# A change to a kernel

A Trainium2 kernel in Tile. Each change is traced through the code before it is run; then its result is given, and at the end why.

## The inputs

From the reference program:

~~~python
D_MODEL = 1024
BATCH = 1
SEQ = 256
DEPTH = 4
N_MIXERS = 3
BLOCK = 128
ROPE_THETA = 10000.0
NORM_EPS = 1e-6
A_HEADS = 8
A_HEAD_DIM = D_MODEL // (2 * A_HEADS)
A_V_DIM = 2 * A_HEAD_DIM
A_IN = 4 * A_HEADS * A_HEAD_DIM + A_HEADS * A_V_DIM
B_HEADS = 16
B_HEAD_DIM = D_MODEL // B_HEADS
B_IN = 3 * B_HEADS * B_HEAD_DIM
C_HEADS = 16
C_KV_HEADS = 2
C_GROUP = C_HEADS // C_KV_HEADS
C_HEAD_DIM = 64
WINDOW = 128
C_IN = (C_HEADS + 2 * C_KV_HEADS) * C_HEAD_DIM
ROPE_DIM = 64
FFN_HIDDEN = -(-8 * D_MODEL // (3 * 256)) * 256
N_A = (DEPTH + 2) // 3
N_B = (DEPTH + 1) // 3
N_C = DEPTH // 3
kernel_name = "hybrid_diff_stickbreak_swasink_trunk"
_drawn_inputs = setup_inputs
def setup_inputs(seed: int = 0) -> dict:
    key = jax.random.key(seed)
    ks = jax.random.split(key, 16)
    f32 = jnp.float32
    def dense(k, shape, fan_in):
        return jax.random.normal(k, shape, f32) * (fan_in ** -0.5)
    x = jax.random.normal(ks[0], (BATCH, SEQ, D_MODEL), f32)
    positions = jnp.broadcast_to(jnp.arange(SEQ, dtype=jnp.int32)[None, :], (BATCH, SEQ))
    norm_gains = 1.0 + 0.02 * jax.random.normal(ks[1], (DEPTH, 4, D_MODEL), f32)
    a_w_in = dense(ks[2], (N_A, D_MODEL, A_IN), D_MODEL)
    a_w_out = dense(ks[3], (N_A, A_HEADS * A_V_DIM, D_MODEL), A_HEADS * A_V_DIM)
    a_lambda = 0.1 * jax.random.normal(ks[4], (N_A, 4, A_HEAD_DIM), f32)
    a_subln = 1.0 + 0.02 * jax.random.normal(ks[5], (N_A, A_V_DIM), f32)
    b_w_in = dense(ks[6], (N_B, D_MODEL, B_IN), D_MODEL)
    b_w_out = dense(ks[7], (N_B, B_HEADS * B_HEAD_DIM, D_MODEL), B_HEADS * B_HEAD_DIM)
    c_w_in = dense(ks[8], (N_C, D_MODEL, C_IN), D_MODEL)
    c_w_out = dense(ks[9], (N_C, C_HEADS * C_HEAD_DIM, D_MODEL), C_HEADS * C_HEAD_DIM)
    c_sinks = 0.5 * jax.random.normal(ks[10], (N_C, C_HEADS), f32)
    ffn_w_gate = dense(ks[11], (DEPTH, D_MODEL, FFN_HIDDEN), D_MODEL)
    ffn_w_up = dense(ks[12], (DEPTH, D_MODEL, FFN_HIDDEN), D_MODEL)
    ffn_w_down = dense(ks[13], (DEPTH, FFN_HIDDEN, D_MODEL), FFN_HIDDEN)
    return {"x": x, "positions": positions, "norm_gains": norm_gains,
            "a_w_in": a_w_in, "a_w_out": a_w_out, "a_lambda": a_lambda, "a_subln": a_subln,
            "b_w_in": b_w_in, "b_w_out": b_w_out,
            "c_w_in": c_w_in, "c_w_out": c_w_out, "c_sinks": c_sinks,
            "ffn_w_gate": ffn_w_gate, "ffn_w_up": ffn_w_up, "ffn_w_down": ffn_w_down}
def setup_inputs(seed=0):
    import zlib
    import numpy as np
    out = dict(_drawn_inputs(seed))
    spreads = {}
    factors = {'c_sinks': 3.939}
    for name, (base, spread) in spreads.items():
        noise = np.random.default_rng([zlib.crc32(name.encode()), seed]).standard_normal(out[name].shape)
        drawn = base * np.exp(spread * noise) if base else spread * noise
        out[name] = __import__('jax').numpy.asarray(drawn.astype(out[name].dtype))
    for name, factor in factors.items():
        out[name] = (out[name] * factor).astype(out[name].dtype)
    return out
~~~

## The kernel

This version passes the check below.

~~~python
import math
from contextlib import ExitStack
import concourse.bass as bass
import concourse.tile as tile
from concourse import mybir
from concourse._compat import with_exitstack
from concourse.masks import make_identity
F32 = mybir.dt.float32
F32R = mybir.dt.float32r
BF16 = mybir.dt.bfloat16
I32 = mybir.dt.int32
U16 = mybir.dt.uint16
AF = mybir.ActivationFunctionType
ALU = mybir.AluOpType
AX = mybir.AxisListType
PSUM = bass.MemoryType.PSUM
P = 128
D = 1024
KT = D // P
DEPTH = 4
EPS = 1e-6
HIDDEN = 2816
NCH = HIDDEN // 256
NEG = -1.0e30
SCALE = 0.125
THETA = 10000.0
RING = 11
STAGE = 4
AHEAD = 3
LAG = 8
TMP = 8
STEPS = 4
WARM = 30
BANKS = {"tp": 1, "mm": 1, "acc": 2}
COLUMN_NS = 1.0 / 2.4
class Emitter:
    def __init__(self, load_dma, split, n_units, edges):
        self.t = 0.0
        self.load_dma, self.split, self.n, self.edges = load_dma, split, n_units, edges
        self.issued = self.loaded = 0
        self.pos = [0, 0]
        self.ring = {}
        self.events = set()
        self.limit = 0
        self.tasks = []
    def spawn(self, gen):
        self.tasks.append([self.t, gen, None])
    def set(self, key):
        self.events.add(key)
    def fetch(self, n):
        while self.issued < min(n, self.n):
            self.load_dma(self.issued)
            self.issued += 1
    def advance(self):
        free = self.pos[1] + RING
        while self.loaded < min((self.pos[0] + AHEAD if self.pos[0] else 2), free, self.limit):
            self.fetch(self.loaded + STAGE)
            self.ring[self.loaded] = self.split(self.loaded)
            self.loaded += 1
    def run_task(self, task):
        while True:
            try:
                what = task[1].send(None)
            except StopIteration:
                return False
            if what[0] == "d":
                task[0] = self.t + what[1]
                return True
            if what[0] == "e" and what[1] not in self.events:
                task[2] = what[1]
                return True
    def run_main(self, m):
        s = m["s"]
        value = None
        if m["want"] == "w":
            u = self.pos[s]
            value = self.ring[u]
            self.pos[s] += 1
            if s == 1:
                self.ring.pop(u)
            m["want"] = None
        try:
            what = m["gen"].send(value)
        except StopIteration:
            m["done"] = True
            return
        if what[0] == "d":
            m["ready"] = self.t + what[1]
            m["want"] = None
        elif what[0] == "e":
            m["want"] = what[1]
        else:
            m["want"] = "w"
    def can(self, m):
        if m["done"]:
            return False
        if m["want"] is None:
            return True
        if m["want"] == "w":
            s = m["s"]
            lag = self.pos[0] - self.pos[1]
            return self.pos[s] in self.ring and (lag < LAG if s == 0 else lag > 0)
        return m["want"] in self.events
    def run(self, gens):
        mains = [dict(s=s, gen=g, ready=0.0, want=None, done=False) for s, g in enumerate(gens)]
        while True:
            self.advance()
            ran = False
            for task in list(self.tasks):
                if task[2] is not None and task[2] in self.events:
                    task[2] = None
                if task[2] is None and task[0] <= self.t:
                    if not self.run_task(task):
                        self.tasks.remove(task)
                    ran = True
                    break
            if ran:
                continue
            behind = any(self.pos[1] < w <= self.pos[0] for w in self.edges)
            order = mains[::-1] if behind else mains
            if self.pos[1] == 0:
                order = sorted(order, key=lambda m: m["want"] is not None)
            for m in order:
                if self.can(m) and m["ready"] <= self.t:
                    self.run_main(m)
                    ran = True
                    break
            if ran:
                continue
            times = [x[0] for x in self.tasks if x[2] is None] + [m["ready"] for m in mains if self.can(m)]
            if not times:
                assert all(m["done"] for m in mains) and not self.tasks, "the emission is stuck"
                return
            self.t = max(self.t, min(times))
@with_exitstack
def trunk_kernel(ctx, tc, x, positions, norm_gains, a_w_in, a_w_out, a_lambda, a_subln, b_w_in, b_w_out,
                 c_w_in, c_w_out, c_sinks, w_gate, w_up, w_down, out, depth=DEPTH):
    nc = tc.nc
    cst = ctx.enter_context(tc.tile_pool(name="cst", bufs=1))
    ringp = ctx.enter_context(tc.tile_pool(name="ringp", bufs=RING))
    stagep = ctx.enter_context(tc.tile_pool(name="stagep", bufs=STAGE))
    wk = ctx.enter_context(tc.tile_pool(name="wk", bufs=2))
    sm = ctx.enter_context(tc.tile_pool(name="sm", bufs=2))
    ps = ctx.enter_context(tc.tile_pool(name="ps", bufs=1, space=PSUM))
    def bank(tag, s, shape, name):
        return ps.tile(shape, F32, tag=f"{tag}{s}", name=name, bufs=BANKS[tag])
    class Start:
        def __init__(self, engine):
            self.engine, self.on = engine, True
        def __getattr__(self, op):
            call = getattr(self.engine, op)
            def run(*args, **kw):
                i = call(*args, **kw)
                return tc.keep_in_program_order(i) if self.on else i
            return run
    act, dve, pool, pe = (Start(e) for e in (nc.scalar, nc.vector, nc.gpsimd, nc.tensor))
    units, edges = [], []
    def cols_unit(w, kt0, n_kt, c0, n):
        units.append([(0, n_kt * n, w[kt0 * P:(kt0 + n_kt) * P, c0:c0 + n].rearrange("(k p) n -> p k n", p=P), n_kt, n)])
    def chunk512(w, c0):
        for u in range(4):
            cols_unit(w, 2 * u, 2, c0, 512)
    def chunk256(w, c0):
        for u in range(2):
            cols_unit(w, 4 * u, 4, c0, 256)
    def rows_unit(w, kt):
        units.append([(0, 1024, w[kt * P:(kt + 1) * P, :].rearrange("(k p) n -> p k n", p=P), 1, 1024)])
    def gate_up(i, c):
        for u in range(4):
            rows = slice(2 * u * P, (2 * u + 2) * P)
            cols = slice(256 * c, 256 * c + 256)
            units.append([
                (j * 256, 512, w[i, rows, cols].rearrange("(k p) n -> p k n", p=P), 2, 256)
                for j, w in enumerate((w_gate, w_up))])
    def downs(c):
        return range(c - 1, c) if 0 < c < NCH - 2 else range(NCH - 3, NCH) if c == NCH - 1 else ()
    for i in range(depth):
        kind, inst = i % 3, i // 3
        if kind in (0, 1):
            w_in, w_out = (a_w_in[inst], a_w_out[inst]) if kind == 0 else (b_w_in[inst], b_w_out[inst])
            for g in range(2):
                for part in range(3):
                    chunk512(w_in, part * 1024 + 512 * g)
        else:
            w_in, w_out = c_w_in[inst], c_w_out[inst]
            chunk256(w_in, 1024)
            for g in range(4):
                chunk256(w_in, 256 * g)
        edges.append(len(units))
        for kt in range(KT):
            rows_unit(w_out, kt)
        for c in range(NCH):
            gate_up(i, c)
            for d in downs(c):
                for j in range(2):
                    rows_unit(w_down[i], 2 * d + j)
        edges.append(len(units))
    staged = {}
    def load_dma(u):
        t = stagep.tile([P, 1024], F32, tag="stage", name=f"stage_{u}")
        parts = units[u]
        if len(parts) == 1:
            _, _, src, n_kt, n = parts[0]
            nc.sync.dma_start(t.rearrange("p (k n) -> p k n", n=n), src)
        else:
            tv = t.rearrange("p (k g n) -> p k g n", g=2, n=256)
            for j, (_, _, src, _, _) in enumerate(parts):
                nc.sync.dma_start(tv[:, :, j, :], src)
        staged[u] = t
    def split(u):
        t = staged.pop(u)
        hi = ringp.tile([P, 1024], F32R, tag="hi", name=f"hi_{u}")
        lo = ringp.tile([P, 1024], F32R, tag="lo", name=f"lo_{u}")
        act.activation(hi, t, AF.Copy)
        dve.tensor_tensor(lo, t, hi.bitcast(F32), ALU.subtract)
        return hi, lo
    em = Emitter(load_dma, split, len(units), edges)
    zero = wk.tile([P, P], BF16, tag="t2k", name="zero", bufs=TMP)
    dve.memset(zero, 0.0)
    warm = bank("acc", 0, [P, P], "warm")
    for _ in range(WARM):
        nc.tensor.matmul(warm, zero, zero, start=True, stop=True)
    pos_i = sm.tile([P, 2], I32, name="pos_i", bufs=1)
    nc.scalar.dma_start(pos_i, positions.rearrange("b (s p) -> p (b s)", p=P))
    rows = wk.tile([P, P], F32, tag="t2k", name="rows", bufs=TMP)
    nc.scalar.dma_start(rows, norm_gains.rearrange("l n (k p) -> (l n k) p", p=P))
    xs = [cst.tile([P, D], F32, name=f"x_{s}") for s in range(2)]
    for h in range(2):
        nc.sync.dma_start(xs[0][:, 512 * h:512 * h + 512], x[0, 0:P, 512 * h:512 * h + 512])
    em.fetch(2)
    nc.sync.dma_start(xs[1], x[0, P:2 * P, :])
    subr = wk.tile([2, P], F32, tag="t2k", name="subr", bufs=TMP)
    lam_in = wk.tile([P, 2, 2, 2, 64], F32, tag="t2k", name="lam_in", bufs=TMP)
    nsink = sm.tile([P, 16], F32, name="nsink", bufs=1)
    nc.scalar.dma_start(subr, a_subln)
    nc.scalar.dma_start(lam_in, a_lambda.rearrange("i (a b) d -> (i a b d)", b=2).partition_broadcast(P))
    nc.scalar.dma_start(nsink, c_sinks[0].partition_broadcast(P))
    inv = sm.tile([P, 32], F32, name="inv", bufs=1)
    mhalf = sm.tile([P, 8], F32, name="mhalf", bufs=1)
    quarter = sm.tile([P, 1], F32, name="quarter", bufs=1)
    pool.memset(quarter, math.pi / 2)
    act.activation(sm.tile([P, 1], F32, tag="preload", name="preload", bufs=1), quarter, AF.Sin)
    for j in range(32):
        pool.memset(inv[:, j:j + 1], THETA ** (-2.0 * j / 64))
    pool.memset(mhalf, -0.5)
    ident = cst.tile([P, P], F32, name="ident")
    make_identity(nc, ident)
    identb = cst.tile([P, P], BF16, name="identb")
    pool.tensor_copy(identb, ident)
    masks = {n: cst.tile([P, P], BF16, name=f"mask_{n}") for n in ("causal", "strict", "before")}
    for n, op, sign in (("causal", ALU.is_ge, 1), ("strict", ALU.is_gt, 1), ("before", ALU.is_gt, -1)):
        m = masks[n]
        pool.memset(m, 0.0)
        pool.affine_select(out=m, in_=m, compare_op=op, fill=NEG, base=0, pattern=[[-sign, P]], channel_multiplier=sign)
    reset = cst.tile([P, 256], F32, name="reset")
    pool.memset(reset, 0.0)
    pool.memset(reset[:, 255:256], 1.0)
    tpg = bank("acc", 1, [P, P], "tp_gain")
    nc.tensor.transpose(tpg, rows, ident)
    gains = cst.tile([P, P], F32, name="gains")
    gsub = sm.tile([P, 2], F32, name="gsub", bufs=1)
    lam_init = [0.8 - 0.6 * math.exp(-0.3 * i) for i in (0, 3)]
    nlam = sm.tile([P, 2], F32, name="nlam", bufs=1)
    cosf = cst.tile([P, 2, 64], F32, name="cosf")
    sinf = cst.tile([P, 2, 64], F32, name="sinf")
    def tables():
        magic = 12582912.0
        posf = sm.tile([P, 2], F32, name="posf", bufs=1)
        r, k, kh, kl, c = (wk.tile([P, 64], F32, tag="t2k", name=f"rt_{n}", bufs=TMP) for n in ("r", "k", "kh", "kl", "c"))
        dve.tensor_copy(posf, pos_i)
        for s in range(2):
            dve.tensor_scalar(r[:, 32 * s:32 * s + 32], inv, posf[:, s:s + 1], None, ALU.mult)
        dve.tensor_scalar(k, r, 1.0 / (2 * math.pi), magic, ALU.mult, ALU.add)
        dve.tensor_scalar(k, k, -magic, None, ALU.add)
        dve.tensor_scalar(kh, k, 1.0 / 2048, magic, ALU.mult, ALU.add)
        dve.tensor_scalar(kh, kh, -magic, 2048.0, ALU.add, ALU.mult)
        yield
        dve.tensor_tensor(kl, k, kh, ALU.subtract)
        yield
        p0 = math.floor(2 * math.pi * 2.0 ** 9) / 2.0 ** 9
        p1 = math.floor((2 * math.pi - p0) * 2.0 ** 21) / 2.0 ** 21
        p2 = 2 * math.pi - p0 - p1
        for kk, pc in ((kh, p0), (kl, p0), (kh, p1), (kl, p1), (k, p2)):
            dve.scalar_tensor_tensor(r, kk, -pc, r, ALU.mult, ALU.add)
            yield
        lim = 3.1415925
        dve.tensor_scalar(r, r, lim, -lim, ALU.min, ALU.max)
        yield
        act.activation(c, r, AF.Abs)
        rv = r.rearrange("p (s n) -> p s n", s=2)
        cv = c.rearrange("p (s n) -> p s n", s=2)
        for h in range(2):
            act.activation(cosf[:, :, 32 * h:32 * h + 32], cv, AF.Sin, bias=quarter, scale=-1.0)
        act.activation(sinf[:, :, 0:32], rv, AF.Sin, scale=-1.0)
        act.activation(sinf[:, :, 32:64], rv, AF.Sin)
    def scalars():
        lsum = sm.tile([P, 4], F32, tag="lsum", name="lsum", bufs=1)
        lprod = wk.tile([P, 4, 64], F32, tag="t2k", name="lprod", bufs=TMP)
        lv = lam_in.rearrange("p i a b d -> p (i a) b d")
        pool.tensor_tensor(lprod, lv[:, :, 0, :], lv[:, :, 1, :], ALU.mult)
        dve.tensor_reduce(lsum, lprod, AX.X, ALU.add)
        act.activation(lsum, lsum, AF.Exp)
        for j in range(2):
            pool.tensor_scalar(nlam[:, j:j + 1], lsum[:, 2 * j + 1:2 * j + 2], lsum[:, 2 * j:2 * j + 1], -lam_init[j],
                                    ALU.subtract, ALU.add)
        pool.tensor_scalar(nsink, nsink, -1.0, None, ALU.mult)
        tps = bank("acc", 1, [P, 2], "tp_sub")
        nc.tensor.transpose(tps, subr, ident[:2, :2])
        for j in range(2):
            dve.tensor_scalar(gsub[:, j:j + 1], tps[:, j:j + 1], 1.0 - lam_init[j], None, ALU.mult)
    rope_tables = tables()
    next(rope_tables)
    dve.tensor_copy(gains, tpg)
    for _ in range(3):
        next(rope_tables)
    def mm(o, a, b, start, stop, f32=False):
        pe.matmul(o, a, b, start=start, stop=stop)
        n = 1
        for d in o.shape[1:]:
            n *= d
        em.t += n * COLUMN_NS * (4 if f32 else 1)
    def mm3(o, ah, al, bh, bl, first, last):
        mm(o, ah, bh, first, False)
        mm(o, ah, bl, False, False)
        mm(o, al, bh, False, last)
    def transpose(o, i):
        pe.transpose(o, i, ident)
        em.t += P * COLUMN_NS * 4
    def rstd_of(name, s, ss, more=EPS, extra=None):
        u = sm.tile([P, 1], F32, tag=f"u{s}", name=f"u_{name}")
        r = sm.tile([P, 1], F32, tag=f"r{s}", name=f"r_{name}", bufs=3)
        pool.tensor_scalar(u, ss, more, extra, ALU.add, *([ALU.add] if extra else []))
        pool.tensor_tensor(r, u, mhalf[:, 0:1], ALU.pow)
        return r
    def first_halves(s, tps, gs, th, tl, name):
        ys = []
        for half in range(2):
            y = wk.tile([P, 4, P], F32, tag="t2k", name=f"y_{name}_{half}", bufs=TMP)
            dve.tensor_tensor(y, tps[half], gs[half].unsqueeze(2).to_broadcast([P, 4, P]), ALU.mult)
            ys.append(y)
            if s == 0:
                next(rope_tables)
        for half in range(2):
            hs = slice(4 * half, 4 * half + 4)
            act.activation(th[:, hs, :], ys[half], AF.Copy)
            dve.tensor_tensor(tl[:, hs, :], ys[half], th[:, hs, :].bitcast(F32), ALU.subtract)
            if s == 0:
                for _ in rope_tables if half else range(2):
                    next(rope_tables, None)
                em.limit = half + 1
                em.advance()
        em.limit = len(units)
    def pre_norm(s, n, name):
        ss = sm.tile([P, 1], F32, tag=f"ss{s}", name=f"ss_{name}")
        th = wk.tile([P, KT, P], F32R, tag=f"xh{s}", name=f"xh_{name}", bufs=1)
        tl = wk.tile([P, KT, P], F32R, tag=f"xl{s}", name=f"xl_{name}", bufs=1)
        tps, gs = [], []
        for half in range(2):
            tp = bank(("tp", "mm")[half], s, [P, 4, P], f"tp_{name}_{half}")
            for j in range(4):
                kt = 4 * half + j
                transpose(tp[:, j, :], xs[s][:, kt * P:(kt + 1) * P])
            tps.append(tp)
            gs.append(gains[:, n * KT + 4 * half:n * KT + 4 * half + 4])
        if act.on:
            first_halves(s, tps, gs, th, tl, name)
        else:
            for half in range(2):
                for j in range(4):
                    act.activation(th[:, 4 * half + j, :], tps[half][:, j, :], AF.Copy, scale=gs[half][:, j:j + 1])
                for j in range(4):
                    kt = 4 * half + j
                    dve.scalar_tensor_tensor(tl[:, kt, :], tps[half][:, j, :], gs[half][:, j:j + 1], th[:, kt, :].bitcast(F32),
                                             ALU.mult, ALU.subtract)
        junk = wk.tile([P, D], BF16, tag="junk", name=f"junk_{name}", bufs=1)
        act.activation(junk, xs[s], AF.Square, scale=1.0 / 32, accum_out=ss)
        return th, tl, rstd_of(name, s, ss)
    def load_gain(i, n):
        t = wk.tile([P, D], F32, tag="gain", name=f"gain_{i}_{n}")
        nc.sync.dma_start(t, norm_gains[i, n].partition_broadcast(P))
        return t
    gain_tiles = {}
    def gain_of(i, n):
        if (i, n) not in gain_tiles:
            gain_tiles[i, n] = load_gain(i, n)
        return gain_tiles[i, n]
    def post_norm(s, acc, gain, name):
        ss = sm.tile([P, 2], F32, tag=f"ssp{s}", name=f"ssp_{name}")
        junk = wk.tile([P, D], BF16, tag="junk", name=f"junk_{name}", bufs=1)
        mg = [wk.tile([P, 512], F32, tag="t2k", name=f"mg_{name}{h}", bufs=TMP) for h in range(2)]
        for h in range(2):
            act.activation(junk[:, h * 512:(h + 1) * 512], acc[h], AF.Square, scale=1.0 / 32, accum_out=ss[:, h:h + 1])
        r = rstd_of(name, s, ss[:, 0:1], ss[:, 1:2], EPS)
        for h in range(2):
            dve.tensor_tensor(mg[h], acc[h], gain[:, h * 512:(h + 1) * 512], ALU.mult)
        for h in range(2):
            cs = slice(h * 512, (h + 1) * 512)
            dve.scalar_tensor_tensor(xs[s][:, cs], mg[h], r, xs[s][:, cs], ALU.mult, ALU.add)
    def rows_product(acc, ah, al, w, first, last):
        cols = [slice(h * 512, (h + 1) * 512) for h in range(2)]
        if last:
            for h, cs in enumerate(cols):
                mm3(acc[h], ah, al, w[0][:, cs], w[1][:, cs], first, last)
        else:
            for v in range(2):
                for h, cs in enumerate(cols):
                    mm(acc[h], ah, w[v][:, cs], first and v == 0, False)
            for h, cs in enumerate(cols):
                mm(acc[h], al, w[0][:, cs], False, False)
    def out_proj(s, oT, name, last):
        acc = None
        for kt in range(KT):
            yield ("e", (name, "o", kt))
            w = yield ("w",)
            if acc is None:
                yield ("e", (name, "s", last))
                acc = [bank("acc", s, [P, 512], f"acc_{name}_{h}") for h in range(2)]
            oh, ol = (t[:, kt % 4, :] for t in oT[kt // 4])
            rows_product(acc, oh, ol, w, kt == 0, kt == KT - 1)
        return acc
    def project(s, xn, n, units_, name, first, tag="mm"):
        b = bank("acc" if first else tag, s, [P, n], f"mm_{name}")
        per = KT // units_
        for u in range(units_):
            w = yield ("w",)
            js = [(per * u + j, slice(j * n, (j + 1) * n)) for j in range(per)]
            for kt, cs in js:
                for v in range(2):
                    mm(b, xn[0][:, kt, :], w[v][:, cs], kt == 0 and v == 0, False)
            for kt, cs in js:
                mm(b, xn[1][:, kt, :], w[0][:, cs], False, kt == KT - 1)
        return b
    def rope(b, n, cr, sr, name, outs=None):
        t1 = wk.tile([P, n, 64], F32, tag="t2k", name=f"t1_{name}", bufs=TMP)
        t2 = wk.tile([P, n, 64], F32, tag="t2k", name=f"t2_{name}", bufs=TMP)
        bv = b.rearrange("p (h d) -> p h d", d=64)
        dve.tensor_tensor(t1, bv, cr.unsqueeze(1).to_broadcast([P, n, 64]), ALU.mult)
        b4 = b.rearrange("p (h a d) -> p h a d", a=2, d=32)[:, :, ::-1, :]
        s4 = sr.rearrange("p (a d) -> p a d", a=2).unsqueeze(1).to_broadcast([P, n, 2, 32])
        dve.tensor_tensor(t2.rearrange("p h (a d) -> p h a d", a=2), b4, s4, ALU.mult)
        for o in (outs or [t1]):
            dve.tensor_tensor(o, t1, t2, ALU.add)
        return t1
    def scaled_tables(s, r, name):
        tabs = {}
        for which in "kq":
            tabs[which] = [wk.tile([P, 64], F32, tag=f"{n}{which}{s}", name=f"{n}{which}_{name}", bufs=1) for n in ("cr", "sr")]
            for t, f in zip(tabs[which], (cosf, sinf)):
                if which == "k":
                    dve.tensor_scalar(t, f[:, s, :], r, None, ALU.mult)
                else:
                    dve.tensor_scalar(t, f[:, s, :], r, SCALE, ALU.mult, ALU.mult)
        return tabs
    def four_transposes(s, src, dst, name):
        tp = bank("tp", s, [P, 4, P], name)
        for j in range(4):
            transpose(tp[:, j, :], src[:, j * P:(j + 1) * P])
        act.activation(dst, tp, AF.Copy)
    kT, V = {}, {}
    def queries(s, n, name):
        return wk.tile([P, n, P], F32, tag=f"qT{s}", name=f"qT_{name}", bufs=1)
    def score_banks(s, n, name):
        return [bank("acc", s, [P, 2, n], f"sc_{name}{j}") for j in range(2)]
    def score_products(s, sc, q, k, mask):
        for p in range(2):
            for kb in range(s + 1):
                for j in range(2):
                    hs = slice(64 * j, 64 * j + 64)
                    mm(sc[j][:, p, kb * P:(kb + 1) * P], q(p)[hs], k(p, kb)[hs], p == 0 and kb == 0, False, True)
        for j in range(2):
            kbs = [kb for kb in range(s + 1) if mask(kb) is not None]
            for kb in kbs:
                mm(sc[j][:, :, kb * P:(kb + 1) * P], identb, mask(kb).unsqueeze(1).to_broadcast([P, 2, P]), False, kb == kbs[-1])
    def by_dma(src, n, name):
        planes = wk.tile([P, 2, n * P], U16, tag="t2k", name=f"hp_{name}", bufs=TMP)
        pool.tensor_copy(planes, src.bitcast(U16).rearrange("p (n w) -> p w n", w=2))
        turned = wk.tile([P, 2, n, P], U16, tag="t2k", name=f"hq_{name}", bufs=TMP)
        nc.sync.dma_start_transpose(turned.rearrange("p w b t -> p (w b) t"), planes.rearrange("p w n -> p (w n)"))
        return turned
    def words(dst, turned):
        pool.tensor_copy(dst.bitcast(U16).rearrange("p b (t w) -> p w b t", w=2), turned)
    def two_groups(s, name):
        return [[wk.tile([P, 4, P], F32R, tag=f"o{p}{s}", name=f"o{p}_{name}{g}") for p in "hl"] for g in range(2)]
    def split_rows(oT, sl, src, scale=None):
        hi, lo = oT[0][:, sl, :], oT[1][:, sl, :]
        if scale is None:
            act.activation(hi, src, AF.Copy)
            dve.tensor_tensor(lo, src, hi.bitcast(F32), ALU.subtract)
        else:
            act.activation(hi, src, AF.Copy, scale=scale)
            dve.scalar_tensor_tensor(lo, src, scale, hi.bitcast(F32), ALU.mult, ALU.subtract)
    def layer_a(s, i, xn):
        inst = i // 3
        name = f"a{i}{s}"
        nk = s + 1
        tabs = scaled_tables(s, xn[2], name)
        oT = two_groups(s, name)
        wT, st, qT = {}, {}, {}
        def turned(chunk, g, which):
            t = rope(chunk, 8, *tabs[which], f"{name}{g}{which}")
            yield ("d", 2000)
            dst = None
            if which == "k":
                dst = kT[g, s] = wk.tile([P, 4, P], F32, tag=f"kT{g}{s}", name=f"kT_{name}{g}", bufs=1)
            else:
                dst = qT[g] = queries(s, 4, f"{name}{g}")
            four_transposes(s, t.rearrange("p h d -> p (h d)"), dst, f"tt_{name}{g}{which}")
            em.set((name, which, g))
            if which == "k":
                yield from scores(g)
        def scores(g):
            yield ("e", (name, "q", g))
            if s:
                yield ("e", (f"a{i}0", "k", g))
            yield ("d", 700)
            wT[g] = wk.tile([P, 4, nk, P], F32, tag=f"wT{s}", name=f"wT_{name}{g}", bufs=1)
            l = st[g] = sm.tile([P, 2, 4], F32, tag=f"l{s}", name=f"l_{name}{g}", bufs=2)
            el = st[g, "el"] = sm.tile([P, 4], F32, tag=f"el{s}", name=f"el_{name}{g}", bufs=2)
            ws = {}
            for step in range(3):
                if step < 2:
                    h0 = 2 * step
                    hs = slice(h0, h0 + 2)
                    sc = score_banks(s, nk * P, f"{name}{g}{h0}")
                    score_products(s, sc, lambda p: qT[g][:, h0 + p, :], lambda p, kb: kT[g, kb][:, h0 + p, :],
                                   lambda kb: masks["causal"] if kb == s else None)
                    nm = sm.tile([P, 2, 2], F32, tag=f"nm{s}", name=f"nm_{name}{g}{h0}")
                    e = [wk.tile([P, 2, nk * P], F32, tag="t2k", name=f"e{c}_{name}{g}{h0}", bufs=TMP) for c in range(2)]
                    if step:
                        em.set((name, "s", g))
                    for c in range(2):
                        dve.tensor_reduce(nm[:, c, :], sc[c], AX.X, ALU.max, negate=True)
                    for c in range(2):
                        for h in range(2):
                            act.activation(e[c][:, h, :], sc[c][:, h, :], AF.Exp, bias=nm[:, c, h:h + 1],
                                                 accum_out=l[:, c, h0 + h:h0 + h + 1])
                    r = sm.tile([P, 2], F32, tag=f"rl{s}", name=f"rl_{name}{g}{h0}")
                    dve.reciprocal(r, l[:, 1, hs])
                    dve.scalar_tensor_tensor(r, r, nlam[:, inst:inst + 1], l[:, 0, hs], ALU.mult, ALU.mult)
                    w = ws[step] = wk.tile([P, 2, nk * P], F32, tag=f"as{s}", name=f"w_{name}{g}{h0}", bufs=STEPS)
                    for h in range(2):
                        dve.scalar_tensor_tensor(w[:, h, :], e[1][:, h, :], r[:, h:h + 1], e[0][:, h, :], ALU.mult, ALU.add)
                    yield ("d", 3500)
                if step > 0:
                    if step == 2:
                        yield ("d", 1500)
                    tp = bank("tp", s, [P, 2, nk, P], f"tw_{name}{g}{step}")
                    for h in range(2):
                        for kb in range(nk):
                            transpose(tp[:, h, kb, :], ws[step - 1][:, h, kb * P:(kb + 1) * P])
                    act.activation(wT[g][:, 2 * step - 2:2 * step], tp, AF.Copy)
                    yield ("d", 300)
            lv = l[:, 0, :]
            dve.scalar_tensor_tensor(el, lv, EPS, lv, ALU.mult, ALU.mult)
            em.set((name, "w", g))
        def values(g):
            yield ("e", (name, "w", g))
            if s:
                yield ("e", (f"a{i}0", "v", g))
            yield ("d", 500)
            o = bank("tp", s, [P, 4, P], f"pv_{name}{g}")
            for h in range(4):
                for kb in range(nk):
                    mm(o[:, h, :], wT[g][:, h, kb, :], V[g, kb][:, h * P:(h + 1) * P], kb == 0, kb == nk - 1, True)
            ss = sm.tile([P, 4], F32, tag=f"os{s}", name=f"os_{name}{g}")
            junk = wk.tile([P, D], BF16, tag="junk", name=f"junk_{name}{g}", bufs=1)
            for h in range(4):
                act.activation(junk[:, h * P:(h + 1) * P], o[:, h, :], AF.Square, accum_out=ss[:, h:h + 1])
            dve.scalar_tensor_tensor(ss, ss, 1.0 / P, st[g, "el"], ALU.mult, ALU.add)
            pool.tensor_tensor(ss, ss, mhalf[:, 0:4], ALU.pow)
            on = wk.tile([P, 4, P], F32, tag="t2k", name=f"on_{name}{g}", bufs=TMP)
            dve.tensor_tensor(on, o, ss.unsqueeze(2).to_broadcast([P, 4, P]), ALU.mult)
            yield ("d", 4200)
            tp = bank("tp", s, [P, 4, P], f"to_{name}{g}")
            for h in range(4):
                transpose(tp[:, h, :], on[:, h, :])
            split_rows(oT[g], slice(0, 4), tp, gsub[:, inst:inst + 1])
            yield ("d", 900)
            for h in range(4):
                em.set((name, "o", 4 * g + h))
        for g in range(2):
            for which in "qkv":
                chunk = yield from project(s, xn, 512, 4, f"{name}{g}{which}", g == 0 and which == "q")
                if which == "v":
                    V[g, s] = wk.tile([P, 512], F32, tag=f"V{g}{s}", name=f"V_{name}{g}", bufs=1)
                    act.activation(V[g, s], chunk, AF.Copy, scale=xn[2])
                    em.set((name, "v", g))
                    em.spawn(values(g))
                    yield ("d", 600)
                else:
                    em.spawn(turned(chunk, g, which))
                    yield ("d", 1500)
        return oT, name
    def layer_b(s, i, xn):
        name = f"b{i}{s}"
        nk = s + 1
        n = nk * P
        oT = two_groups(s, name)
        aT, qT = {}, {}
        def turned(chunk, g, which):
            t = wk.tile([P, 512], F32, tag="t2k", name=f"t_{name}{g}{which}", bufs=TMP)
            act.activation(t, chunk, AF.Copy, scale=xn[2])
            yield ("d", 900)
            dst = None
            if which == "k":
                dst = kT[g, s] = wk.tile([P, 4, P], F32, tag=f"kT{g}{s}", name=f"kT_{name}{g}", bufs=1)
            else:
                dst = qT[g] = queries(s, 4, f"{name}{g}")
            four_transposes(s, t, dst, f"tt_{name}{g}{which}")
            em.set((name, which, g))
            if which == "k":
                yield from scores(g)
        def scores(g):
            yield ("e", (name, "q", g))
            if s:
                yield ("e", (f"b{i}0", "k", g))
            yield ("d", 700)
            aT[g] = wk.tile([P, 4, 2, nk, P], F32, tag=f"wT{s}", name=f"aT_{name}{g}", bufs=1)
            as_ = {}
            for step in range(3):
                if step < 2:
                    p0 = 2 * step
                    sc = score_banks(s, n, f"{name}{g}{p0}")
                    score_products(s, sc, lambda p: qT[g][:, p0 + p, :], lambda p, kb: kT[g, kb][:, p0 + p, :],
                                   lambda kb: masks["strict"] if kb == s else None)
                    b, f, sm = [], [], []
                    for j in range(2):
                        f.append(wk.tile([P, 2, n], F32, tag="t2k", name=f"f{j}_{name}{g}{p0}", bufs=TMP))
                        sm.append(wk.tile([P, 2, n], F32, tag="t2k", name=f"s{j}_{name}{g}{p0}", bufs=TMP))
                        b.append(wk.tile([P, 2, n], F32, tag=f"as{s}", name=f"b{j}_{name}{g}{p0}", bufs=STEPS))
                        pool.memset(f[j][:, :, n - 1:n], 0.0)
                    for j in range(2):
                        act.activation(f[j][:, :, 0:n - 1], sc[j][:, :, 1:n], AF.Sigmoid, scale=-SCALE)
                        act.activation(b[j], sc[j], AF.Sigmoid, scale=SCALE)
                    for j in range(2):
                        for p in (1, 0):
                            dve.tensor_tensor_scan(sm[j][:, p, ::-1], f[j][:, p, ::-1],
                                                         reset[:, 256 - n:256][:, ::-1], 0.0, ALU.mult, ALU.max)
                        dve.tensor_tensor(b[j], b[j], sm[j], ALU.mult)
                    as_[step] = b
                    if step:
                        em.set((name, "s", g))
                    yield ("d", 3500)
                if step > 0:
                    if step == 2:
                        yield ("d", 1500)
                    for p in range(2):
                        tp = bank("tp", s, [P, 2, nk, P], f"ta_{name}{g}{2 * step - 2 + p}")
                        for j in range(2):
                            for kb in range(nk):
                                transpose(tp[:, j, kb, :], as_[step - 1][j][:, p, kb * P:(kb + 1) * P])
                        act.activation(aT[g][:, 2 * step - 2 + p], tp, AF.Copy)
                        yield ("d", 300)
            em.set((name, "w", g))
        def values(g):
            yield ("e", (name, "w", g))
            if s:
                yield ("e", (f"b{i}0", "v", g))
            yield ("d", 500)
            o = bank("tp", s, [P, 4, P], f"pv_{name}{g}")
            for p in range(4):
                for j in range(2):
                    for kb in range(nk):
                        mm(o[64 * j:64 * j + 64, p, :], V[g, kb][:, p * P + 64 * j:p * P + 64 * j + 64], aT[g][:, p, j, kb, :],
                           kb == 0, kb == nk - 1, True)
            split_rows(oT[g], slice(0, 4), o)
            yield ("d", 900)
            for h in range(4):
                em.set((name, "o", 4 * g + h))
        for g in range(2):
            for which in "qkv":
                chunk = yield from project(s, xn, 512, 4, f"{name}{g}{which}", g == 0 and which == "q")
                if which == "v":
                    V[g, s] = wk.tile([P, 512], F32, tag=f"V{g}{s}", name=f"V_{name}{g}", bufs=1)
                    act.activation(V[g, s], chunk, AF.Copy, scale=xn[2])
                    em.set((name, "v", g))
                    em.spawn(values(g))
                    yield ("d", 600)
                else:
                    em.spawn(turned(chunk, g, which))
                    yield ("d", 600)
        return oT, name
    def layer_c(s, i, xn):
        name = f"c{i}{s}"
        nk = s + 1
        n = nk * P
        tabs = scaled_tables(s, xn[2], name)
        oT = two_groups(s, name)
        def keys(chunk):
            kd = wk.tile([P, 2, 2, 64], F32, tag="t2k", name=f"kd_{name}", bufs=TMP)
            rope(chunk[:, 0:P], 2, *tabs["k"], f"{name}k", [kd[:, :, 0, :], kd[:, :, 1, :]])
            V["c", s] = wk.tile([P, P], F32, tag=f"V0{s}", name=f"V_{name}", bufs=1)
            act.activation(V["c", s], chunk[:, P:2 * P], AF.Copy, scale=xn[2])
            yield ("d", 1200)
            tp = bank("tp", s, [P, 2, P], f"tk_{name}")
            for c in range(2):
                transpose(tp[:, c, :], kd[:, c].rearrange("p a d -> p (a d)"))
            t = kT["c", s] = wk.tile([P, 2, P], F32, tag=f"kT0{s}", name=f"kT_{name}", bufs=1)
            act.activation(t, tp, AF.Copy)
            em.set((name, "k"))
        def heads(chunk, g):
            t = rope(chunk, 4, *tabs["q"], f"{name}{g}q")
            yield ("d", 1300)
            tp = bank("tp", s, [P, 2, P], f"tq_{name}{g}")
            for p in range(2):
                transpose(tp[:, p, :], t.rearrange("p h d -> p (h d)")[:, p * P:(p + 1) * P])
            qT = queries(s, 2, f"{name}{g}")
            act.activation(qT, tp, AF.Copy)
            yield ("e", (name, "k"))
            if s:
                yield ("e", (f"c{i}0", "k"))
            yield ("d", 700)
            kv = g // 2
            pT = wk.tile([P, 2, 2, nk, P], F32, tag=f"wT{s}", name=f"pT_{name}{g}", bufs=1)
            sc = score_banks(s, n, f"{name}{g}")
            score_products(s, sc, lambda p: qT[:, p, :], lambda p, kb: kT["c", kb][:, kv, :],
                           lambda kb: masks["causal" if kb == s else "before"])
            em.set((name, "s", g))
            nm = sm.tile([P, 2, 2], F32, tag=f"nm{s}", name=f"nm_{name}{g}")
            es = sm.tile([P, 2, 2], F32, tag=f"es{s}", name=f"es_{name}{g}")
            l = sm.tile([P, 2, 2], F32, tag=f"l{s}", name=f"l_{name}{g}")
            sink = nsink[:, 4 * g:4 * g + 4].rearrange("p (b j) -> p j b", j=2)
            for j in range(2):
                dve.tensor_reduce(nm[:, j, :], sc[j], AX.X, ALU.max, negate=True)
            dve.tensor_tensor(nm, nm, sink, ALU.min)
            dve.tensor_tensor(es, nm, sink, ALU.subtract)
            e = [wk.tile([P, 2, n], F32, tag=f"as{s}", name=f"e{j}_{name}{g}", bufs=STEPS) for j in range(2)]
            for j in range(2):
                for p in range(2):
                    act.activation(e[j][:, p, :], sc[j][:, p, :], AF.Exp, bias=nm[:, j, p:p + 1],
                                         accum_out=l[:, j, p:p + 1])
            act.activation(es, es, AF.Exp)
            dve.tensor_tensor(l, l, es, ALU.add)
            dve.reciprocal(l, l)
            for j in range(2):
                dve.tensor_tensor(e[j], e[j], l[:, j, :].unsqueeze(2).to_broadcast([P, 2, n]), ALU.mult)
            yield ("d", 6000)
            for p in range(2):
                tp = bank("tp", s, [P, 2, nk, P], f"tpr_{name}{g}{p}")
                for j in range(2):
                    for kb in range(nk):
                        transpose(tp[:, j, kb, :], e[j][:, p, kb * P:(kb + 1) * P])
                act.activation(pT[:, p], tp, AF.Copy)
                yield ("d", 500)
            o = bank("tp", s, [P, 2, P], f"pv_{name}{g}")
            for p in range(2):
                for j in range(2):
                    for kb in range(nk):
                        mm(o[64 * j:64 * j + 64, p, :], V["c", kb][:, 64 * kv:64 * kv + 64], pT[:, p, j, kb, :],
                           kb == 0, kb == nk - 1, True)
            split_rows(oT[g // 2], slice(2 * (g % 2), 2 * (g % 2) + 2), o)
            yield ("d", 600)
            for h in range(2):
                em.set((name, "o", 2 * g + h))
        for part in range(5):
            chunk = yield from project(s, xn, 256, 2, f"{name}{part}", part == 0)
            if part == 0:
                em.spawn(keys(chunk))
            else:
                em.spawn(heads(chunk, part - 1))
            yield ("d", 2000)
        return oT, name
    def ffn(s, i, xn):
        name = f"f{i}{s}"
        half = sm.tile([P, 1], F32, tag=f"half{s}", name=f"half_{name}", bufs=1)
        hsq = sm.tile([P, 1], F32, tag=f"hsq{s}", name=f"hsq_{name}", bufs=1)
        dve.tensor_scalar(half, xn[2], 0.5, None, ALU.mult)
        dve.tensor_tensor(hsq, half, xn[2], ALU.mult)
        acc = None
        hT = {}
        def down(c):
            nonlocal acc
            yield ("e", (name, "h", c))
            for j in range(2):
                w = yield ("w",)
                if acc is None:
                    acc = [bank("acc", s, [P, 512], f"acc_{name}_{q}") for q in range(2)]
                j2 = 2 * (c % 2) + j
                rows_product(acc, hT[c][0][:, j2, :], hT[c][1][:, j2, :], w, c == 0 and j == 0, c == NCH - 1 and j == 1)
            del hT[c]
        def turn(c, h):
            yield ("d", 2600)
            turned = by_dma(h, 2, f"{name}{c}")
            yield ("d", 4200)
            if c % 2 == 0:
                hT[c] = hT[c + 1] = [wk.tile([P, 4, P], F32R, tag=f"o{q}{s}", name=f"hT{q}_{name}{c}") for q in "hl"]
            t = wk.tile([P, 2, P], F32, tag="t2k", name=f"hx_{name}{c}", bufs=TMP)
            words(t, turned)
            split_rows(hT[c], slice(2 * (c % 2), 2 * (c % 2) + 2), t)
            em.set((name, "h", c))
        for c in range(NCH):
            chunk = yield from project(s, xn, 512, 4, f"{name}{c}", c == 0, ("tp", "mm")[c % 2])
            t = wk.tile([P, 256], F32, tag=f"as{s}", name=f"t_{name}{c}", bufs=STEPS)
            h = wk.tile([P, 256], F32, tag=f"as{s}", name=f"h_{name}{c}", bufs=STEPS)
            act.activation(t, chunk[:, 0:256], AF.Tanh, scale=half)
            dve.scalar_tensor_tensor(t, t, 1.0, chunk[:, 0:256], ALU.add, ALU.mult)
            dve.scalar_tensor_tensor(h, t, hsq, chunk[:, 256:512], ALU.mult, ALU.mult)
            if c < NCH - 1:
                em.spawn(turn(c, h))
            for d in downs(c):
                if d < NCH - 1:
                    yield from down(d)
        tp = bank("mm", s, [P, 2, P], f"th_{name}")
        for j in range(2):
            transpose(tp[:, j, :], h[:, j * P:(j + 1) * P])
        hT[c] = [wk.tile([P, 4, P], F32R, tag=f"o{q}{s}", name=f"hT{q}_{name}{c}") for q in "hl"]
        split_rows(hT[c], slice(2 * (c % 2), 2 * (c % 2) + 2), tp)
        em.set((name, "h", c))
        yield ("d", 700)
        yield from down(NCH - 1)
        return acc
    def stream(s):
        if s:
            yield ("d", 1500)
        for i in range(depth):
            kind = i % 3
            xn = pre_norm(s, 4 * i, f"n{i}{s}")
            yield ("d", 600)
            if i == 0 and s:
                scalars()
                act.on = dve.on = pool.on = pe.on = False
            gain = gain_of(i, 1)
            oT, name = yield from (layer_a, layer_b, layer_c)[kind](s, i, xn)
            acc = yield from out_proj(s, oT, name, (1, 1, 3)[kind])
            post_norm(s, acc, gain, f"m{i}{s}")
            yield ("d", 4000)
            gain = gain_of(i, 3)
            xn = pre_norm(s, 4 * i + 2, f"q{i}{s}")
            yield ("d", 600)
            acc = yield from ffn(s, i, xn)
            post_norm(s, acc, gain, f"e{i}{s}")
            if i < depth - 1:
                yield ("d", 4000)
        for h in range(2):
            cs = slice(h * 512, (h + 1) * 512)
            nc.sync.dma_start(out[0, s * P:(s + 1) * P, cs], xs[s][:, cs])
    em.run([stream(0), stream(1)])
_INS = ["x", "positions", "norm_gains", "a_w_in", "a_w_out", "a_lambda", "a_subln", "b_w_in", "b_w_out", "c_w_in",
        "c_w_out", "c_sinks", "ffn_w_gate", "ffn_w_up", "ffn_w_down"]
_OUTS = [((1, 256, 1024), "float32")]
def kernel(**inputs):
    import numpy as _np
    import concourse.bacc as _bacc
    from concourse.bass_utils import run_bass_kernel_spmd as _run
    nc = _bacc.Bacc("TRN2", target_bir_lowering=False, num_devices=1, dynamic_dma_scratch_size=1024)
    arrays, args = {}, []
    for name in _INS:
        a = _np.ascontiguousarray(inputs[name])
        arrays[f"in_{name}_dram"] = a
        args.append(nc.dram_tensor(f"in_{name}_dram", a.shape, mybir.dt.from_np(a.dtype), kind="ExternalInput").ap())
    for j, (shape, dtype) in enumerate(_OUTS):
        dt = mybir.dt.from_np(_np.dtype(dtype))
        args.append(nc.dram_tensor(f"out_{j}_dram", shape, dt, kind="ExternalOutput").ap())
    with tile.TileContext(nc) as tc:
        trunk_kernel(tc, *args)
    r = _run(nc, [arrays], core_ids=[0])
    return r.results[0]["out_0_dram"]
~~~

## The check

Each version is built for the chip and then run in the instruction-level simulator with its race detector on. The run must end, and the outputs must be finite and agree with the reference within bounds. A version can fail by a data race, a semaphore race, a deadlock, NaN or inf, wrong values, a read of memory that it has not written, or a refusal by the build. The simulator fills memory that was never written with NaN and refuses most reads of bytes that still belong to an earlier tile. Tile gives a tile its slot at its first write; tiles of one tag take their slots in the order in which the code first writes them, while other ready work may be reordered; a deadlock over slots is found when the kernel is built.

## Change 1, to the kernel above

~~~diff
--- before.py
+++ after.py
@@ -184,8 +184,8 @@
         else:
             w_in, w_out = c_w_in[inst], c_w_out[inst]
             chunk256(w_in, 1024)
-            for g in range(4):
-                chunk256(w_in, 256 * g)
+            for g in range(2):
+                chunk512(w_in, 512 * g)
         edges.append(len(units))
         for kt in range(KT):
             rows_unit(w_out, kt)
@@ -698,22 +698,30 @@
             t = kT["c", s] = wk.tile([P, 2, P], F32, tag=f"kT0{s}", name=f"kT_{name}", bufs=1)
             act.activation(t, tp, AF.Copy)
             em.set((name, "k"))
-        def heads(chunk, g):
-            t = rope(chunk, 4, *tabs["q"], f"{name}{g}q")
-            yield ("d", 1300)
-            tp = bank("tp", s, [P, 2, P], f"tq_{name}{g}")
-            for p in range(2):
-                transpose(tp[:, p, :], t.rearrange("p h d -> p (h d)")[:, p * P:(p + 1) * P])
-            qT = queries(s, 2, f"{name}{g}")
-            act.activation(qT, tp, AF.Copy)
+        def heads(chunk, kv):
+            t = rope(chunk, 8, *tabs["q"], f"{name}{kv}q")
+            yield ("d", 2000)
+            qT = queries(s, 4, f"{name}{kv}")
+            four_transposes(s, t.rearrange("p h d -> p (h d)"), qT, f"tq_{name}{kv}")
             yield ("e", (name, "k"))
             if s:
                 yield ("e", (f"c{i}0", "k"))
             yield ("d", 700)
-            kv = g // 2
-            pT = wk.tile([P, 2, 2, nk, P], F32, tag=f"wT{s}", name=f"pT_{name}{g}", bufs=1)
+            e = []
+            for g in (2 * kv, 2 * kv + 1):
+                if kv:
+                    yield ("e", (name, "t", g - 2))
+                e.append(weights(qT, kv, g))
+                yield ("d", 3500 if g % 2 == 0 else 2500)
+            for g in (2 * kv, 2 * kv + 1):
+                if g == 2:
+                    yield ("e", (name, "o", 3))
+                yield from values(e[g % 2], kv, g)
+                yield ("d", 1500)
+        def weights(qT, kv, g):
             sc = score_banks(s, n, f"{name}{g}")
-            score_products(s, sc, lambda p: qT[:, p, :], lambda p, kb: kT["c", kb][:, kv, :],
+            q0 = 2 * (g % 2)
+            score_products(s, sc, lambda p: qT[:, q0 + p, :], lambda p, kb: kT["c", kb][:, kv, :],
                            lambda kb: masks["causal" if kb == s else "before"])
             em.set((name, "s", g))
             nm = sm.tile([P, 2, 2], F32, tag=f"nm{s}", name=f"nm_{name}{g}")
@@ -734,7 +742,9 @@
             dve.reciprocal(l, l)
             for j in range(2):
                 dve.tensor_tensor(e[j], e[j], l[:, j, :].unsqueeze(2).to_broadcast([P, 2, n]), ALU.mult)
-            yield ("d", 6000)
+            return e
+        def values(e, kv, g):
+            pT = wk.tile([P, 2, 2, nk, P], F32, tag=f"wT{s}", name=f"pT_{name}{g}", bufs=1)
             for p in range(2):
                 tp = bank("tp", s, [P, 2, nk, P], f"tpr_{name}{g}{p}")
                 for j in range(2):
@@ -742,6 +752,7 @@
                         transpose(tp[:, j, kb, :], e[j][:, p, kb * P:(kb + 1) * P])
                 act.activation(pT[:, p], tp, AF.Copy)
                 yield ("d", 500)
+            em.set((name, "t", g))
             o = bank("tp", s, [P, 2, P], f"pv_{name}{g}")
             for p in range(2):
                 for j in range(2):
@@ -752,8 +763,9 @@
             yield ("d", 600)
             for h in range(2):
                 em.set((name, "o", 2 * g + h))
-        for part in range(5):
-            chunk = yield from project(s, xn, 256, 2, f"{name}{part}", part == 0)
+        for part in range(3):
+            n_cols = 512 if part else 256
+            chunk = yield from project(s, xn, n_cols, n_cols // 128, f"{name}{part}", part == 0)
             if part == 0:
                 em.spawn(keys(chunk))
             else:
~~~

### Trace

1. The diff, in order.
 - Unit list: layer c's query columns change from four `chunk256` (2 units each, 4 k-tiles × 256) to two `chunk512` (4 units each, 2 k-tiles × 512).
 - `heads(chunk, kv)`: `rope` over 8 heads (tag t2k), `qT` becomes [P,4,P] under `qT{s}`, `four_transposes` on bank `tp{s}`, then new loops with events `"t"` and `"o"`.
 - `weights`: takes `score_banks`, tags `nm`, `es`, `l`, `as{s}`; it returns `e`.
 - `values`: `pT` on tag `wT{s}`, `tp` banks, event `"t"`.
 - Part loop: 3 parts, `n_cols` 256 or 512, units 2 or 4.

2. Do the units agree with `project`? Before: 2 + 4·2 = 10 units. After: 2 + 2·4 = 10. Part 0: n=256, units 256//128=2, per=4, slices j·256 for j in 0..3, matching `cols_unit(w, 4*u, 4, c0, 256)`. Parts 1, 2: n=512, units 4, per=2, slices j·512 for j in 0..1, matching `cols_unit(w, 2*u, 2, c0, 512)`. Columns 0..511 and 512..1023 are the 16 query heads. `edges.append(len(units))` still counts them. Closed.

3. Bank shapes. A [P,512] F32 tile is 2048 bytes, one bank. Tags tp0, tp1, mm0, mm1 with one slot and acc0, acc1 with two make eight banks; the count is unchanged. Part 0 takes `acc`, parts 1 and 2 `mm`.

4. Head indexing. Chunk kv holds heads 8kv..8kv+7. `four_transposes` puts heads 2j, 2j+1 in `qT[:, j, :]`. For g=2kv+(g%2), q0=2(g%2), so p=0,1 picks pairs q0, q0+1: heads 8kv+4(g%2)+2p+j = 4g+2p+j. The sink slice `4 * g:4 * g + 4` rearranged "(b j)" gives 4g+2b+j, the same. kv group = head//8 = kv. `oT[g // 2]` slots 2(g%2)+p give row tile kt=2g+p; head 2kt+j = 4g+2p+j. It agrees.

5. `rope` with n=8: t1, t2 are [P,8,64] F32, 2048 bytes, the t2k slot size already used by layer a. `b.rearrange` on [P,512] works as in layer a. Chunk is unscaled; tabs["q"] carry r·SCALE. Keys use duplicates in both 64-row halves, so `k(p,kb)[hs]` matches.

6. The lambda: `lambda p: qT[:, q0 + p, :]` is called inside `score_products` at once, so no late binding. `weights` is a plain function: does any `yield` remain in it? Its body runs from `sc` through the multiply to `return e`, and the old `yield ("d", 6000)` was removed. So `e.append(weights(...))` appends the list. Inside `weights` the local `e` is its own list. In `values`, parameter `e` is `e[g % 2]`, and `e[j][:, p, ...]` uses it. Good.

7. `as{s}` slots: STEPS=4. g=0 takes 2, g=1 takes 2, full. kv=1, g=2 needs the first two, read last by the transposes of `values` g=0. The code waits on `(name, "t", 0)`, set after both p passes emit. g=3 waits on "t",1. First writes are thus emitted after the last reads of the older tiles. Could the slots be held by earlier users? Layer b's tiles and the previous FFN's t, h are already emitted and consumed: post_norm of that layer was emitted after. The following FFN's t uses `as{s}` after out_proj, which needs every "o".

8. `qT{s}` has bufs=1. kv=1's `four_transposes` writes the new qT; must kv=0's reads be emitted first? Reads of the old qT are in `weights` g=1, which follows g=0 by 3500. The old code spaced heads at 2000 with the same tag and relied on time. Here kv=1's task is spawned after four more units plus a d of 2000, then waits 2000 before qT. Kv=0: 2000, wait for key, 700, g0, 3500, g1: about 6200 from its spawn, plus any wait for a key. Kv=1: the main waits 2000 first, then part 2 takes matmuls: 8 k-tiles × 3 × 512 columns /2.4 = 5120 ns, then spawn, plus 2000: about 9120 minimum. `em.t` also advances with other emissions, and both tasks share it. The margin is 2900 ns. For s=1, kv=0 also waits for `(c{i}0,"k")`, set by stream 0 earlier since units go to stream 0 first (`lag > 0`).

9. Is timing a hard order? Tasks are served before mains when due, one at a time. A task's delay starts from its own emission's time. Kv=0's chain: task due at T+2000 runs promptly (late by at most one main step). `keys` was spawned before part 1, due at 1200, so its key event precedes. Lateness per step is one main chunk: a `project` unit is 2·3·512/2.4 = 1280 ns. A `down` is 3·1024/2.4 = 1280. Steps: 2000, 700, 3500: three latenesses, up to about 3840 worst, but kv=1 begins only after main work of four units, each counted in the same `em.t`, and its own delays 2000+2000 also incur lateness. With the other stream interleaving, more time passes before part 2 finishes, which lengthens kv=1 as well. Sum worst 6200+3840 = 10040 against 9120 minimum; on average lateness is half, near 8100. Overlap is not expected, though not excluded.

10. What if they did cross? Then kv=1's qT write comes before g=1's reads in program order; the slot is bufs=1 and the copy waits for release of the old tile, whose readers' matmuls lie behind the transposes on in-order PE: a deadlock. At crossing, g=1's score tiles would be later than kv=1's `tp` use, whose next `tp{s}` users wait for the copy. This is a risk, not a certainty.

11. The acc banks. score_banks needs both `acc{s}` slots; out_proj takes acc after `yield ("e", (name, "s", last))` with last=3 for kind 2, set in `weights(g=3)`. The event is set before the softmax reads of `sc` are emitted? `weights` has no yield after `em.set`, so the reads are emitted in the same call. g=3's scores cannot come after acc. Out_proj begins with event "o",0 then a unit, then "s",3: does weights g=3 depend on out_proj? It waits on "t",1, set by kv=0's values, which waits for nothing. No cycle. Out_proj holds a taken unit while waiting, and the ring limit 11 with LAG 8 is the existing arrangement; stream 1 can still move since its units are in the ring.

12. `wT{s}` for pT: bufs=1. g=0's pT, last read by its pv matmuls emitted in the same `values`; g=1 follows sequentially; g=2 waits "o",3, set at the end of g=1. Ordered. Bytes 2·2·nk·512 ≤ 4096, as before.

13. `tp{s}` bank: kv=1's tq against kv=0's tpr/pv. Each use writes then evacuates without a yield between: tpr→copy before yield; pv→`split_rows` before yield. No straddle. The `mm` bank: part 2's bank is taken when project starts, after `yield ("d", 2000)`; part 1's rope is emitted at spawn, at the same time, before part 2. Good. `project` itself allocates by first matmul.

14. Small tags: `nm`, `es`, `l` have 2 slots and are fully used within `weights`. `l{s}` is shared with layer a. `oT` tag `o{p}{s}` has 2 slots, unchanged. t2k has 8 slots: t1 of kv=1 lives 2000; at most a few others. The t2k tile t1 of kv=0 is read by transposes 2000 later, while stream 1 and FFN allocate two or three each; layer a holds the same span.

15. Space: qT{s} grows nothing, since layers a and b already use 4·P. Nothing else grows.

16. Weighing. Indices, units, banks and slot reuse agree. The riskiest new access is kv=1's write of `qT{s}` before g=1's reads, ordered only by delays of about 9100 against 6200; the events `"t"` and `"o"` close the `as` and `wT` tags. A pass is forecast, with a slot deadlock at build as the remaining risk.

Verdict before the run: it passes the check (chance of passing: 80 in 100).

### Result

The version passed the check. It also gave the right result on a Trainium2 chip.

## Why change 1 passed

A near version deadlocked:

~~~text
DeadlockException: Deadlock detected!
Tile gain_3_1_8553 (needed by I-8554, InstDMACopy from kernel.py::380) is waiting for a slot of tag 'gain' of pool 'wk' (bufs=2); all of that tag's slots are held by gain_2_1_5933, gain_2_3_6804.
Tile pv_c211_6672 (needed by I-6673, InstMatmult from kernel.py::153) is waiting for a slot of tag 'tp1' of pool 'ps' (bufs=1); all of that tag's slots are held by tpr_c2120_6666.
Tile pT_c212_6665 (needed by I-6671, InstActivation from kernel.py::153) is waiting for a slot of tag 'wT1' of pool 'wk' (bufs=1); all of that tag's slots are held by pT_c211_6639.
[cut]
~~~

From that version to this one:

~~~diff
--- before.py
+++ after.py
@@ -708,11 +708,15 @@
                 yield ("e", (f"c{i}0", "k"))
             yield ("d", 700)
-            e = weights(qT, kv, 2 * kv)
-            yield ("d", 3500)
-            e2 = weights(qT, kv, 2 * kv + 1)
-            yield ("d", 2500)
-            yield from values(e, kv, 2 * kv)
-            yield ("d", 1500)
-            yield from values(e2, kv, 2 * kv + 1)
+            e = []
+            for g in (2 * kv, 2 * kv + 1):
+                if kv:
+                    yield ("e", (name, "t", g - 2))
+                e.append(weights(qT, kv, g))
+                yield ("d", 3500 if g % 2 == 0 else 2500)
+            for g in (2 * kv, 2 * kv + 1):
+                if g == 2:
+                    yield ("e", (name, "o", 3))
+                yield from values(e[g % 2], kv, g)
+                yield ("d", 1500)
         def weights(qT, kv, g):
             sc = score_banks(s, n, f"{name}{g}")
@@ -749,4 +753,5 @@
                 act.activation(pT[:, p], tp, AF.Copy)
                 yield ("d", 500)
+            em.set((name, "t", g))
             o = bank("tp", s, [P, 2, P], f"pv_{name}{g}")
             for p in range(2):
~~~

The delicate place is `pT`. Its tag `wT{s}` has one slot. `values` fills it through bank `tp{s}`, which also has one slot, and pauses at `yield ("d", 500)` after each copy, before the `pv` products read `pT`.

The near version's message shows another head group entering that pause. `pT_c212` waits for the `wT1` slot held by `pT_c211`. That tile's remaining reader, likely the matmul I-6673 into `pv_c211`, waits for `tp1`. `tp1` is held by `tpr_c2120`, whose reader is likely I-6671, the copy into `pT_c212`. This closes a cycle. The `gain` line likely follows from the stall.

There, kv=0 and kv=1 were separate tasks kept apart only by delays. The present loop adds `if g == 2: yield ("e", (name, "o", 3))`. Event `"o"` 3 is set at the end of `values` for g=1, after its `pv` products and `split_rows` are emitted. So g=2's first transposes and copy come later in program order. Within one kv, `yield from values` runs in sequence. The rule that tiles of a tag get slots in written order is from the check's text; the cycle is from the message.

The waits on `(name, "t", g - 2)` similarly put g=2 and g=3's `as{s}` tiles after the transposes that read the tiles they replace.

The trace in hindsight. Step 12 decided it: "g=2 waits "o",3, set at the end of g=1". It did not spell out the cycle through `tp1` that this wait prevents; step 16 instead ranked the `qT{s}` write as riskiest.

Step 9 is false in "late by at most one main step": `run` serves the first due task in list order, so other tasks add lateness too. For s=1, one `score_products` call adds 8·128·4/2.4 + 4·256/2.4, about 2133 ns. Its "Sum worst 6200+3840" is therefore no bound.

Step 10 is false in "a deadlock". kv=1's transposes write `tp{s}` and do not need the `qT{s}` slot, so g=1's score products behind them on PE can still run. The next `tp{s}` user, `values` for g=0, is written after those products, so the copy would only wait for them.

The result shows that the build found no slot deadlock over `qT{s}`. It does not show whether the two crossed, and other delay values are not run.

To carry over. When work of one layer is split into tasks that yield between filling a one-slot tile and reading it, check that the next task cannot, in that gap, take the shared PSUM bank for a copy into a tile of the same tag; an event ensures this, a delay alone does not.
